# A change to a kernel

A Trainium2 kernel in Tile for eight cores. Each change is traced through the code before it is run; then its result is given, and at the end why.

## The inputs

From the reference program:

~~~python
D_MODEL = 1024
BATCH = 1
SEQ = 512
DEPTH = 1
CHUNK = 64
N_META = 16
QBLK = 128
SB_HEADS = 8
SB_HEAD_DIM = D_MODEL // SB_HEADS
DF_HEADS = 8
DF_HEAD_DIM = D_MODEL // (2 * DF_HEADS)
SB_W = SB_HEADS * SB_HEAD_DIM
DF_QK_W = DF_HEADS * 2 * DF_HEAD_DIM
DF_V_W = DF_HEADS * 2 * DF_HEAD_DIM
IN_W = 3 * SB_W + 2 * DF_QK_W + DF_V_W
D_FF = -(-(8 * D_MODEL) // (3 * 256)) * 256
EPS = 1e-6
kernel_name = 'hybrid_stickbreak_diffattn_block'
_drawn_inputs = setup_float32
def setup_float32(seed: int = 0) -> dict:
    key = jax.random.key(0)
    ks = jax.random.split(key, 20)
    f32 = jnp.float32
    nrm = lambda k, shape, scale: (jax.random.normal(k, shape, f32) * scale)
    gain = lambda k, shape: 1.0 + 0.05 * jax.random.normal(k, shape, f32)
    return {
        'x': jax.random.normal(ks[0], (BATCH, SEQ, D_MODEL), f32),
        'meta': nrm(ks[1], (N_META, D_MODEL), 1.0),
        'norm_mix_g': gain(ks[2], (DEPTH, D_MODEL)),
        'w_in': nrm(ks[3], (DEPTH, D_MODEL, IN_W), D_MODEL ** -0.5),
        'w_gate': nrm(ks[4], (DEPTH, D_MODEL, 2 * D_MODEL), D_MODEL ** -0.5),
        'b_gate': nrm(ks[5], (DEPTH, 2 * D_MODEL), 0.1),
        'lam_q1': nrm(ks[6], (DEPTH, DF_HEAD_DIM), 0.1),
        'lam_k1': nrm(ks[7], (DEPTH, DF_HEAD_DIM), 0.1),
        'lam_q2': nrm(ks[8], (DEPTH, DF_HEAD_DIM), 0.1),
        'lam_k2': nrm(ks[9], (DEPTH, DF_HEAD_DIM), 0.1),
        'subln_g': gain(ks[10], (DEPTH, 2 * DF_HEAD_DIM)),
        'w_br_sb': nrm(ks[11], (DEPTH, SB_W, D_MODEL), SB_W ** -0.5),
        'w_br_df': nrm(ks[12], (DEPTH, DF_V_W, D_MODEL), DF_V_W ** -0.5),
        'w_out': nrm(ks[13], (DEPTH, D_MODEL, D_MODEL), D_MODEL ** -0.5),
        'norm_ffn_g': gain(ks[14], (DEPTH, D_MODEL)),
        'w_ffn_gate': nrm(ks[15], (DEPTH, D_MODEL, D_FF), D_MODEL ** -0.5),
        'w_ffn_up': nrm(ks[16], (DEPTH, D_MODEL, D_FF), D_MODEL ** -0.5),
        'w_ffn_down': nrm(ks[17], (DEPTH, D_FF, D_MODEL), D_FF ** -0.5),
        'norm_final_g': gain(ks[18], (D_MODEL,)),
    }
def setup_float32(seed=0):
    import zlib
    import numpy as np
    out = dict(_drawn_inputs(seed))
    spreads = {}
    factors = {'lam_q1': 172.336, 'lam_k2': 200.0, 'lam_k1': 8.0}
    for name, (base, spread) in spreads.items():
        noise = np.random.default_rng([zlib.crc32(name.encode()), seed]).standard_normal(out[name].shape)
        drawn = base * np.exp(spread * noise) if base else spread * noise
        out[name] = __import__('jax').numpy.asarray(drawn.astype(out[name].dtype))
    for name, factor in factors.items():
        out[name] = (out[name] * factor).astype(out[name].dtype)
    return out
def setup_inputs():
    return {k: jnp.asarray(v).astype(jnp.bfloat16) for k, v in setup_float32(0).items()}
~~~

## The kernel

This version passes the check below. Lines that stand in the diff are not repeated here, as marked.

~~~python
from contextlib import ExitStack
import concourse.bass as bass
from concourse import mybir
from concourse.masks import make_identity
BF = mybir.dt.bfloat16
F32 = mybir.dt.float32
AF = mybir.ActivationFunctionType
ALU = mybir.AluOpType
AX = mybir.AxisListType
ENG = mybir.EngineType
ALL = ("core_a", "core_b", "hbm")
NEG = -1.0e30
EPS = 1e-6
LNEXP = "natural_log_exp_and_others"
def input_shard_spec():
    return {
        "w_gate": (None, None, ALL),
        "b_gate": (None, ALL),
        "w_ffn_gate": (None, None, ALL),
        "w_ffn_up": (None, None, ALL),
        "w_ffn_down": (None, ALL, None),
    }
def kernel(tc, ins, outs):
    nc = tc.nc
    V, S, G, T, Y = nc.vector, nc.scalar, nc.gpsimd, nc.tensor, nc.sync
    pid = nc.partition_id()
    x, meta = ins["x"], ins["meta"]
    HB = [(0, 128), (128, 128), (256, 96)]
# ... lines 29 to 49 stand in the diff
        wv = cp.tile([128, 8, 256], BF, name="wv", tag="u1")
        wgt = cp.tile([128, 8, 256], BF, name="wgt", tag="u2")
        w_in = {n: cp.tile([128, 8, 128], BF, name=f"w_{n}") for n in ("qs", "ks", "qd", "kd")}
        lamv = cp.tile([128, 4, 64], BF, name="lamv")
        def load_in(dst, s):
            Y.dma_start(out=dst, in_=ins["w_in"][0, :, bass.ds(pid * 128 + s * 1024, 128)].rearrange("(k p) c -> p k c", p=128))
        def load_full(name, tagged=None):
            t = cp.tile([128, 8, 1024], BF, name=f"w_{name}")
            for q in range(4):
                Y.dma_start(out=t[:, 2 * q:2 * q + 2, :],
                            in_=ins[name][0, 256 * q:256 * q + 256, :].rearrange("(k p) c -> p k c", p=128))
            return t
        with tc.manual_schedule(engines={ENG.SP}):
            Y.dma_start(out=xt[0][16:128, :], in_=x[0, 0:112, :])
            Y.dma_start(out=xt[0][0:16, :], in_=meta[:, :])
            Y.dma_start(out=vecs[0:8, :], in_=ins["norm_mix_g"][0].rearrange("(k p) -> k p", p=128))
            Y.dma_start(out=xt[1][:], in_=x[0, 112:240, :])
            Y.dma_start(out=xt[2][:], in_=x[0, 240:368, :])
            Y.dma_start(out=xt[3][:], in_=x[0, 368:496, :])
            Y.dma_start(out=xt[4][0:16, :], in_=x[0, 496:512, :])
            load_in(w_in["ks"][:], 1)
            load_in(w_in["qs"][:], 0)
            load_in(w_in["qd"][:], 3)
            load_in(w_in["kd"][:], 4)
            load_in(wv[:, :, 0:128], 2)
            load_in(wv[:, :, 128:256], 5)
            Y.dma_start(out=vecs[8:16, :], in_=ins["norm_ffn_g"][0].rearrange("(k p) -> k p", p=128))
            Y.dma_start(out=vecs[16:18, :], in_=ins["b_gate"][0].rearrange("(k p) -> k p", p=128))
            Y.dma_start(out=vecs[18:19, :], in_=ins["subln_g"][:, :])
            for i, n in enumerate(("lam_q1", "lam_k1", "lam_q2", "lam_k2")):
                Y.dma_start(out=lamv[:, i, :], in_=ins[n][0:1, :].to_broadcast([128, 64]))
# ... lines 81 to 90 stand in the diff
        idb = cp.tile([128, 128], BF, name="idb")
        make_identity(nc, idb[:])
        onesf = cp.tile([128, 128], F32, name="onesf")
        G.memset(onesf[:], 1.0)
        idf = cp.tile([128, 128], F32, name="idf")
        V.tensor_copy(idf[:], idb[:])
        epst = cp.tile([128, 1], F32, name="epst")
# ... lines 98 to 104 stand in the diff
        V.memset(ssq[:], 1.0)
        nones = cp.tile([128, 128], BF, name="nones")
        G.memset(nones[:], -1.0)
        ntri = cp.tile([128, 128], BF, name="ntri")
        G.affine_select(out=ntri[:], in_=nones[:], pattern=[[-1, 128]], compare_op=ALU.is_gt,
                        fill=0.0, base=0, channel_multiplier=1)
        zer = cp.tile([128, 144], BF, name="zer")
        G.memset(zer[:], 0.0)
        cmask = cp.tile([128, 144], BF, name="cmask")
        G.affine_select(out=cmask[:], in_=zer[:], pattern=[[1, 144]], compare_op=ALU.is_gt,
                        fill=NEG, base=0, channel_multiplier=-1)
        vv = cp.tile([128, 5, 256], BF, name="vv")
        G.memset(vv[:, 4, :], 0.0)
        ks = cp.tile([128, 640], BF, name="ks")
        G.memset(ks[:, 528:640], 0.0)
        stab = cp.tile([128, 8], F32, name="stab")
        for h in range(8):
            G.memset(stab[:, h:h + 1], 2.0 ** -(h + 1))
        slope = cp.tile([128, 1], F32, name="slope")
        G.tensor_copy(slope[:], stab[:, bass.ds(pid, 1)])
        qa = [cp.tile([128, 512], BF, name=f"qa{c}") for c in range(2)]
        ka = [cp.tile([128, 528], BF, name=f"ka{c}") for c in range(2)]
        G.memset(ka[0][64:128, :], 0.0)
        G.memset(ka[0][64:65, 256:512], 256.0)
        G.memset(ka[0][64:65, 512:528], 512.0)
        G.iota(ka[0][96:97, 0:512], pattern=[[0, 2], [1, 256]], base=0, channel_multiplier=0, allow_small_or_imprecise_dtypes=True)
        G.iota(ka[0][96:97, 512:528], pattern=[[1, 16]], base=0, channel_multiplier=0, allow_small_or_imprecise_dtypes=True)
        G.tensor_copy(ka[1][64:97, :], ka[0][64:97, :])
        for c in range(2):
            G.tensor_copy(qa[c][64:97, :], slope[64:97, 0:1].to_broadcast([33, 512]))
        dist = cp.tile([128, 128], F32, name="dist")
        G.iota(dist[:], pattern=[[1, 128]], base=0, channel_multiplier=-1, allow_small_or_imprecise_dtypes=True)
        G.tensor_scalar(dist[:], dist[:], 0.0, -2.0, op0=ALU.max, op1=ALU.mult)
        corr = cp.tile([128, 128], BF, name="corr")
        G.tensor_scalar(corr[:], dist[:], slope[:, 0:1], None, op0=ALU.mult)
        G.memset(corr[0:64, 64:128], NEG)
        onesb = cp.tile([128, 128], BF, name="onesb")
        G.memset(onesb[:], 1.0)
        G.memset(hbz[:], 0.0)
        G.memset(zsel[:], 0.0)
        emod = cp.tile([128, 16], F32, name="emod")
# ... lines 146 to 155 stand in the diff
        with tc.collective(
            replica_groups=[list(range(8))],
            shared_outs=[t[:] for t in (r_gate, r_sb, r_df, *r_hn, r_rs, *r_dn, r_y)],
            sems=15,
        ) as cc, tc.manual_schedule(engines={ENG.PE, ENG.Activation}):
            def send(i, out, in_, **kw):
                inc = cc.remote_dma_broadcast_einops(out, in_, remote_sem=cc.sems[i], **kw)
                cc.wait_inc(cc.sems[i], inc, acquire=[out])
            S.preload_act_table_set(LNEXP)
            xg = cp.tile([128, 8, 528], BF, name="xg", tag="u3")
            rstd = cp.tile([128, 5], F32, name="rstd")
            rbc = cp.tile([128, 528], F32, name="rbc")
            vt = cp.tile([128, 32], F32, name="vt")
# ... lines 169 to 177 stand in the diff
            V.tensor_copy(vtm[:], pv[:, 0:8])
            def nrow(i):
                return 128 if i < 4 else 16
            def x_stage(i):
                n = nrow(i)
                pt = bank((128, 8, 128), BF)
                for k in range(8):
                    T.transpose(pt[:, k, 0:n], xt[i][0:n, 128 * k:128 * k + 128], idb[0:n, 0:n])
                V.tensor_tensor(out=xg[:, :, 128 * i:128 * i + n], in0=pt[:, :, 0:n],
                                in1=vtm[:].unsqueeze(2).to_broadcast([128, 8, n]), op=ALU.mult)
                junk = wp.tile([128, 1024], BF, name="junk", tag="junk")
                S.activation(junk[0:n, :], xt[i][0:n, :], AF.Square, scale=1.0 / 32, accum_out=ssq[0:n, i:i + 1])
            def v_stage(i):
                n = nrow(i)
                pvv = bank((128, 256))
                for k in range(8):
                    T.matmul(pvv[0:n, :], lhsT=xg[:, k, 128 * i:128 * i + n], rhs=wv[:, k, :],
                             start=k == 0, stop=k == 7)
                V.tensor_scalar(vv[0:n, i, :], pvv[0:n, :], rstd[0:n, i:i + 1], None, op0=ALU.mult)
            for i in range(5):
                x_stage(i)
            rsqrt(rstd[:], ssq[:], 128)
            dg = cp.tile([128, 5, 128], F32, name="dg", tag="s_dn3")
            V.tensor_tensor(out=dg[:], in0=idf[:].unsqueeze(1).to_broadcast([128, 5, 128]),
                            in1=rstd[:].unsqueeze(2).to_broadcast([128, 5, 128]), op=ALU.mult)
            def proj(w, lo_, n):
                p = bank()
                for k in range(8):
                    T.matmul(p[:, 0:n], lhsT=w[:, k, :], rhs=xg[:, k, lo_:lo_ + n], start=k == 0, stop=k == 7)
# ... lines 207 to 219 stand in the diff
                V.tensor_tensor(out=ks[:, 264 * a:264 * a + 264], in0=pks[a][:, 0:264], in1=rbc[:, 264 * a:264 * a + 264], op=ALU.mult)
            V.scalar_tensor_tensor(out=qs[:], in0=pqs[:], scalar=128.0 ** -0.5, in1=rbc[:, 16:528], op0=ALU.mult, op1=ALU.mult)
            p = proj(w_in["qd"], 16, 512)
            for c in range(2):
# ... lines 224 to 232 stand in the diff
            la = [cp.tile([128, 512], F32, name=f"la{i}", tag=f"y{i}") for i in range(3)]
            aT = [cp.tile([128, 512], BF, name=f"aT{i}") for i in range(3)]
            width = [512, 416, 416]
            def zs(tiles, j, lo_=0):
                b, o = place[j]
                return tiles[b][:, o + lo_:o + 512 - q0[j]]
            for j in (1, 2, 3, 4, 0):
                n = 512 - q0[j]
                T.matmul(zs(zt, j), lhsT=ks[:, 128 * j:128 * j + 128], rhs=qs[:, q0[j]:512], start=j <= 2, stop=False, skip_group_check=True)
                b, o = place[j]
                m0, m = (16, 112) if j == 0 else (0, min(128, n))
                T.matmul(zt[b][:, o:o + m], lhsT=idb[:], rhs=cmask[:, m0:m0 + m], start=False, stop=True, skip_group_check=True)
            for b in (1, 2, 0):
                S.activation(spf[b][:, 0:width[b]], zt[b][:, 0:width[b]], AF.Softplus)
                V.tensor_copy(spb[b][:, 0:width[b]], spf[b][:, 0:width[b]])
            S.preload_act_table_set(LNEXP)
            for a in range(2):
                p = proj(w_in["kd"], 264 * a, 264)
                for c in range(2):
                    V.tensor_tensor(out=ka[c][0:64, 264 * a:264 * a + 264], in0=p[64 * c:64 * c + 64, 0:264],
                                    in1=rbc[64 * c:64 * c + 64, 264 * a:264 * a + 264], op=ALU.mult)
            T.transpose(pv[:], vecs[:], idb[0:32, 0:32])
            V.tensor_copy(vt[:], pv[:])
            gsub = cp.tile([128, 1], F32, name="gsub")
            V.tensor_scalar(gsub[:], vt[:, 18:19], 0.8, None, op0=ALU.mult)
            lsum = cp.tile([128, 2], F32, name="lsum")
            lj = wp.tile([128, 64], F32, name="lj")
            for c in range(2):
                V.scalar_tensor_tensor(out=lj[:], in0=lamv[:, 2 * c, :], scalar=1.0, in1=lamv[:, 2 * c + 1, :],
                                       op0=ALU.mult, op1=ALU.mult, accum_out=lsum[:, c:c + 1])
            lex = cp.tile([128, 2], F32, name="lex")
            S.activation(lex[:], lsum[:], AF.Exp)
            nlam = cp.tile([128, 1], F32, name="nlam")
            V.scalar_tensor_tensor(out=nlam[:], in0=lex[:, 1:2], scalar=-0.2, in1=lex[:, 0:1], op0=ALU.add, op1=ALU.subtract)
            s_df = cp.tile([128, 512], BF, name="s_df")
            st = [{} for _ in range(4)]
            def df_scores(i):
                n = 144 + 128 * i
# ... lines 271 to 287 stand in the diff
                st[i].update(n=n, n1=n1, sc=sc, rem=rem, nmx=nmx)
            def df_exp(i):
                s = st[i]
                n1, nmx, rem, sc = s["n1"], s["nmx"], s["rem"], s["sc"]
# ... lines 292 to 298 stand in the diff
            def df_norm(i):
                den = st[i]["den"]
                if i == 3:
                    V.tensor_tensor(out=den[:, 0:2], in0=den[:, 0:2], in1=den[:, 2:4], op=ALU.add)
                rd = wp.tile([128, 2], F32, name="rd")
                V.reciprocal(rd[:], den[:, 0:2])
                V.tensor_tensor(out=rd[:, 1:2], in0=rd[:, 1:2], in1=nlam[:], op=ALU.mult)
                dgs = wp.tile([128, 2, 128], BF, name="dgs")
                for c in range(2):
                    V.tensor_scalar(dgs[:, c, :], idb[:], rd[:, c:c + 1], None, op0=ALU.mult)
                st[i].update(dgs=dgs)
            def df_trans(i):
                df_norm(i)
                s = st[i]
                pe, dgs = s["pe"], s["dgs"]
                nt = i + 2
                wT = wp.tile([128, 5, 128], BF, name="wT")
                pw = bank((128, 4, 128))
                pw2 = bank((128, 128)) if nt == 5 else None
                for t in range(nt):
                    m = 128 if t < nt - 1 else 16
                    dst = pw[0:m, t, :] if t < 4 else pw2[0:m, :]
                    for c in range(2):
                        T.matmul(dst, lhsT=pe[:, c, 128 * t:128 * t + m], rhs=dgs[:, c, :], start=c == 0, stop=c == 1)
                nf = nt - 1
                V.tensor_copy(wT[:, 0:nf, :], pw[:, 0:nf, :])
                V.tensor_copy(wT[0:16, nf, :], pw[0:16, nf, :] if nf < 4 else pw2[0:16, :])
                s.update(wT=wT, nt=nt)
            def df_out(i):
                s = st[i]
                nt, wT = s["nt"], s["wT"]
                pod = bank((128, 128))
                for t in range(nt):
                    m = 128 if t < nt - 1 else 16
                    T.matmul(pod[:], lhsT=wT[0:m, t, :], rhs=vv[0:m, t, 128:256], start=t == 0, stop=t == nt - 1)
                oss = wp.tile([128, 2], F32, name="oss")
                oj = wp.tile([128, 128], F32, name="oj")
# ... lines 336 to 342 stand in the diff
                T.transpose(pot[:], st[i]["on"][:], idb[:])
                V.tensor_scalar(s_df[:, 128 * i:128 * i + 128], pot[:], gsub[:, 0:1], None, op0=ALU.mult)
            v_stage(0)
            df_scores(3)
            df_exp(3)
            for j in (1, 2, 3, 4, 0):
                for j2 in range(j, 5):
                    T.matmul(zs(zt, j, q0[j2] - q0[j]), lhsT=(ntri if j2 == j else nones)[:], rhs=zs(spb, j2),
                             start=False, stop=j2 == 4, skip_group_check=True)
            for b in (1, 2, 0):
                V.tensor_tensor(out=la[b][:, 0:width[b]], in0=zt[b][:, 0:width[b]], in1=spf[b][:, 0:width[b]], op=ALU.subtract)
                S.activation(aT[b][:, 0:width[b]], la[b][:, 0:width[b]], AF.Exp)
            v_stage(1)
            df_scores(2)
            df_exp(2)
# ... lines 358 to 372 stand in the diff
                if half == 0:
                    pgt[j] = bank()
                for k in range(4 * half, 4 * half + 4):
                    T.matmul(pgt[j][:], lhsT=wgt[:, k, 128 * j:128 * j + 128], rhs=xg[:, k, 16:528], start=k == 0, stop=k == 7, skip_group_check=True)
            def gate_fin(j):
                gt = wp.tile([128, 512], F32, name="gt", tag="gt")
                V.tensor_tensor(out=gt[:], in0=pgt[j][:], in1=rbc[:, 16:528], op=ALU.mult)
                V.tensor_scalar(gt[:], gt[:], bg[:, j:j + 1], -80.0, op0=ALU.add, op1=ALU.max)
                S.activation(gt[:], gt[:], AF.Exp, scale=-1.0)
                S.activation(gt[:], gt[:], AF.Ln, bias=onesf[:, 0:1])
# ... lines 383 to 456 stand in the diff
            with tc.issue_after(cc.last_trigger.ins):
# ... lines 458 to 473 stand in the diff
                    for k in range(4 * half, 4 * half + 4):
                        T.matmul(t[0:m, :], lhsT=w[:, k, o:o + m], rhs=r_hn[half][:, :, k % 4, :], start=k == 0, stop=k == 7, skip_group_check=True)
            for b in range(3):
                ffn(b, 0)
            rcol = cp.tile([128, 4], F32, name="rcol")
            rj = wp.tile([128, 8, 16], F32, name="rj", tag="gt")
            for i in range(4):
                V.scalar_tensor_tensor(out=rj[:], in0=r_rs[:, :, 16 * i:16 * i + 16], scalar=1.0,
                                       in1=idf[:].rearrange("p (r a) -> p r a", a=16), op0=ALU.mult, op1=ALU.mult,
                                       accum_out=rcol[:, i:i + 1])
            for b, (o, m) in enumerate(HB):
                ffn(b, 1)
                tg = wp.tile([128, 512], F32, name="tg", tag="gt")
                sg = wp.tile([128, 512], F32, name="sg", tag="pe", bufs=4)
                V.tensor_tensor(out=tg[0:m, :], in0=acc[b][0][0:m, :], in1=rs[0:m, :], op=ALU.mult)
                S.activation(sg[0:m, :], tg[0:m, :], AF.Silu)
                V.tensor_tensor(out=hid[0:m, b, :].rearrange("p (i r a) -> p r i a", r=8, a=16),
                                in0=acc[b][1][0:m, :].rearrange("p (r i a) -> p r i a", r=8, a=16),
                                in1=sg[0:m, :].rearrange("p (r i a) -> p r i a", r=8, a=16), op=ALU.mult)
            S.preload_act_table_set(LNEXP)
            V.memset(ssf[:], 0.0)
# ... lines 495 to 501 stand in the diff
                        T.matmul(pds[i][h][:], lhsT=hid[0:m, b, 128 * i:128 * i + 128], rhs=wfd[0:m, b, 512 * h:512 * h + 512],
                                 start=b == 0, stop=b == 2, skip_group_check=True)
            def exchange(i):
                s_dn = cp.tile([128, 2, 512], BF, name=f"s_dn{i}", tag=("u1", "u2", "v1", "v2")[i])
# ... lines 506 to 536 stand in the diff
            exchange(0)
            down(1, (2,))
# ... lines 539 to 556 stand in the diff
~~~

## The check

Each version is built for the chip and then run in the instruction-level simulator with its race detector on. The run must end, and the outputs must be finite and agree with the reference within bounds. A version can fail by a data race, a semaphore race, a deadlock, NaN or inf, wrong values, a read of memory that it has not written, or a refusal by the build. The simulator fills memory that was never written with NaN and refuses most reads of bytes that still belong to an earlier tile. Tile gives a tile its slot at its first write; tiles of one tag take their slots in the order in which the code first writes them, while other ready work may be reordered; a deadlock over slots is found when the kernel is built.

## Change 1, to the kernel above

~~~diff
--- before.py
+++ after.py
@@ -29,21 +29,19 @@
     with (
         tc.sbuf_pool(name="const", bufs=1) as cp,
         tc.sbuf_pool(name="work", bufs=2) as wp,
+        tc.psum_pool(name="ps", bufs=4) as pp,
     ):
-        psum = ExitStack()
-        pp = psum.enter_context(tc.psum_pool(name="ps", bufs=4))
-        pp2 = psum.enter_context(tc.psum_pool(name="ps2", bufs=2))
         def bank(shape=(128, 512), dt=F32):
             return pp.tile(list(shape), dt, name="bank", tag="bank")
-        def bank2(shape=(128, 2, 512), dt=F32):
-            return pp2.tile(list(shape), dt, name="bank2", tag="bank2")
+        def bankb(shape=(128, 512), dt=F32):
+            return pp.tile(list(shape), dt, name="bankb", tag="bankb")
         r_gate = cp.tile([128, 2, 8, 64], BF, name="r_gate")
         r_sb = cp.tile([128, 8, 64], BF, name="r_sb")
         r_df = cp.tile([128, 8, 64], BF, name="r_df")
         r_hn = [cp.tile([128, 8, 4, 64], BF, name=f"r_hn{h}") for h in range(2)]
         r_rs = cp.tile([128, 8, 64], F32, name="r_rs")
         r_dn = [cp.tile([128, 2, 512], BF, name=f"r_dn{i}") for i in range(4)]
-        r_y = cp.tile([128, 8, 512], BF, name="r_y")
+        r_y = cp.tile([128, 2, 8, 256], BF, name="r_y")
         xt = [cp.tile([128, 1024], BF, name=f"xt{i}") for i in range(5)]
         vecs = cp.tile([32, 128], BF, name="vecs")
         V.memset(vecs[:], 0.0)
@@ -81,10 +79,12 @@
             Y.dma_start(out=wgt[:], in_=ins["w_gate"][0].rearrange("(k p) c -> p k c", p=128))
             xo = cp.tile([64, 1024], BF, name="xo")
             Y.dma_start(out=xo[:], in_=x[0, bass.ds(pid * 64, 64), :])
-            gfin = cp.tile([32, 512], BF, name="gfin")
-            for h in range(2):
-                Y.dma_start(out=gfin[16 * h:16 * h + 16, :],
-                            in_=ins["norm_final_g"][512 * h:512 * h + 512].unsqueeze(0).to_broadcast([16, 512]))
+            gfin = cp.tile([64, 256], BF, name="gfin")
+            for q in range(2):
+                for h in range(2):
+                    o = 512 * h + 256 * q
+                    Y.dma_start(out=gfin[32 * q + 16 * h:32 * q + 16 * h + 16, :],
+                                in_=ins["norm_final_g"][o:o + 256].unsqueeze(0).to_broadcast([16, 256]))
             wbs = load_full("w_br_sb")
             wbd = load_full("w_br_df")
             wo = load_full("w_out")
@@ -98,7 +98,7 @@
         V.memset(epst[:], EPS)
         zsel = cp.tile([128, 2, 32], BF, name="zsel")
         hbz = cp.tile([128, 2, 4, 4, 32], BF, name="hbz")
-        ssf = cp.tile([32, 4], F32, name="ssf")
+        ssf = cp.tile([64, 4], F32, name="ssf")
         junkb = cp.tile([128, 512], BF, name="junkb")
         V.memset(junkb[:], 0.0)
         ssq = cp.tile([128, 5], F32, name="ssq")
@@ -146,10 +146,11 @@
         G.tensor_copy(emod[:], idf[:, 0:16])
         for r in range(1, 8):
             G.tensor_tensor(out=emod[:], in0=emod[:], in1=idf[:, 16 * r:16 * r + 16], op=ALU.add)
-        pair = cp.tile([32, 2, 16], F32, name="pair")
+        pair = cp.tile([64, 4, 16], F32, name="pair")
         for h in range(2):
             G.tensor_copy(zsel[:, h, 16 * h:16 * h + 16], emod[:])
-            G.tensor_scalar(pair[:, h, :], emod[0:32, :], 2.0 ** -10, None, op0=ALU.mult)
+        for g in range(4):
+            G.tensor_scalar(pair[:, g, :], emod[0:64, :], 2.0 ** -10, None, op0=ALU.mult)
         def rsqrt(out, in_, n):
             S.activation(out, in_, AF.Ln, bias=epst[0:n, 0:1])
             S.activation(out, out, AF.Exp, scale=-0.5)
@@ -169,9 +170,9 @@
             gmix, gffn, bg = vt[:, 0:8], vt[:, 8:16], vt[:, 16:18]
             vtm = cp.tile([128, 8], F32, name="vtm")
             def warm(n):
-                pw_ = bank2()
+                pw_ = bankb()
                 for _ in range(n):
-                    T.matmul(pw_[:, 0, :], lhsT=junkb[:, 0:128], rhs=junkb[:], start=True, stop=True)
+                    T.matmul(pw_[:], lhsT=junkb[:, 0:128], rhs=junkb[:], start=True, stop=True)
             warm(5)
             pv = bank((128, 32), BF)
             T.transpose(pv[:, 0:8], vecs[0:8, :], idb[0:8, 0:8])
@@ -207,13 +208,13 @@
                 return p
             qs = cp.tile([128, 512], BF, name="qs")
             pks = [proj(w_in["ks"], 264 * a, 264) for a in range(2)]
-            pr = bank2()
+            pr = [bankb(), bankb()]
             for i in range(5):
                 n = nrow(i)
-                T.matmul(pr[:, i // 4, 128 * (i % 4):128 * (i % 4) + n], lhsT=onesf[0:n, :], rhs=dg[0:n, i, 0:n], start=True, stop=True,
+                T.matmul(pr[i // 4][:, 128 * (i % 4):128 * (i % 4) + n], lhsT=onesf[0:n, :], rhs=dg[0:n, i, 0:n], start=True, stop=True,
                          skip_group_check=True)
-            S.copy(rbc[:, 0:512], pr[:, 0, :])
-            S.copy(rbc[:, 512:528], pr[:, 1, 0:16])
+            S.copy(rbc[:, 0:512], pr[0][:])
+            S.copy(rbc[:, 512:528], pr[1][:, 0:16])
             S.preload_act_table_set("softplus")
             pqs = proj(w_in["qs"], 16, 512)
             for a in range(2):
@@ -224,9 +225,7 @@
                 V.scalar_tensor_tensor(out=qa[c][0:64, :], in0=p[64 * c:64 * c + 64, :], scalar=0.125,
                                        in1=rbc[64 * c:64 * c + 64, 16:528], op0=ALU.mult, op1=ALU.mult)
             q0 = [0, 112, 240, 368, 496]
-            zt0 = bank()
-            zt12 = bank2()
-            zt = [zt0[:], zt12[:, 0, :], zt12[:, 1, :]]
+            zt = [bankb()[:] for _ in range(3)]
             place = [(0, 0), (1, 0), (2, 0), (2, 272), (1, 400)]
             spf = [cp.tile([128, 512], F32, name=f"spf{i}", tag=f"v{i}") for i in range(3)]
             spb = [cp.tile([128, 512], BF, name=f"spb{i}") for i in range(3)]
@@ -271,17 +270,18 @@
                 n1 = min(n, 512)
                 d0 = n - 128
                 dn = n1 - d0
-                sc = bank2()
+                sc = [bankb(), bankb()]
                 rem = bank((128, 2, 16)) if i == 3 else None
                 for c in range(2):
                     ql = qa[c][0:97, 128 * i:128 * i + 128]
-                    T.matmul(sc[:, c, 0:n1], lhsT=ql, rhs=ka[c][0:97, 0:n1], start=True, stop=False, skip_group_check=True)
-                    T.matmul(sc[:, c, d0:n1], lhsT=idb[:], rhs=corr[:, 0:dn], start=False, stop=True, skip_group_check=True)
+                    T.matmul(sc[c][:, 0:n1], lhsT=ql, rhs=ka[c][0:97, 0:n1], start=True, stop=False, skip_group_check=True)
+                    T.matmul(sc[c][:, d0:n1], lhsT=idb[:], rhs=corr[:, 0:dn], start=False, stop=True, skip_group_check=True)
                     if i == 3:
                         T.matmul(rem[:, c, :], lhsT=ql, rhs=ka[c][0:97, 512:528], start=True, stop=False, skip_group_check=True)
                         T.matmul(rem[:, c, :], lhsT=idb[:], rhs=corr[:, dn:128], start=False, stop=True, skip_group_check=True)
                 nmx = wp.tile([128, 4], F32, name="nmx", bufs=4)
-                V.tensor_reduce(out=nmx[:, 0:2], in_=sc[:, :, 0:n1], axis=AX.X, op=ALU.max, negate=True)
+                for c in range(2):
+                    V.tensor_reduce(out=nmx[:, c:c + 1], in_=sc[c][:, 0:n1], axis=AX.X, op=ALU.max, negate=True)
                 if i == 3:
                     V.tensor_reduce(out=nmx[:, 2:4], in_=rem[:], axis=AX.X, op=ALU.max, negate=True)
                     V.tensor_tensor(out=nmx[:, 0:2], in0=nmx[:, 0:2], in1=nmx[:, 2:4], op=ALU.min)
@@ -292,7 +292,7 @@
                 pe = wp.tile([128, 2, 528], BF, name="pe", tag="pe", bufs=4)
                 den = wp.tile([128, 4], F32, name="den", bufs=4)
                 for c in range(2):
-                    S.activation(pe[:, c, 0:n1], sc[:, c, 0:n1], AF.Exp, bias=nmx[:, c:c + 1], accum_out=den[:, c:c + 1])
+                    S.activation(pe[:, c, 0:n1], sc[c][:, 0:n1], AF.Exp, bias=nmx[:, c:c + 1], accum_out=den[:, c:c + 1])
                     if i == 3:
                         S.activation(pe[:, c, 512:528], rem[:, c, :], AF.Exp, bias=nmx[:, c:c + 1], accum_out=den[:, 2 + c:3 + c])
                 s.update(pe=pe, den=den)
@@ -336,7 +336,7 @@
                 S.activation(oj[:], pod[:], AF.Square, scale=128.0 ** -0.5, accum_out=oss[:, 0:1])
                 rsqrt(oss[:, 1:2], oss[:, 0:1], 128)
                 on = wp.tile([128, 128], BF, name="on")
-                V.tensor_scalar(on[:], pod[:], oss[:, 1:2], None, op0=ALU.mult)
+                S.activation(on[:], pod[:], AF.Copy, scale=oss[:, 1:2])
                 s.update(on=on)
             def df_fin(i):
                 pot = bank((128, 128), BF)
@@ -358,15 +358,6 @@
             v_stage(2)
             v_stage(3)
             v_stage(4)
-            df_scores(1)
-            df_exp(1)
-            df_trans(3)
-            po = bank()
-            for j in range(5):
-                T.matmul(po[:, q0[j]:512], lhsT=vv[:, j, 0:128], rhs=zs(aT, j), start=j == 0, stop=j == 4, skip_group_check=True)
-            s_sb = cp.tile([128, 512], BF, name="s_sb")
-            V.tensor_copy(s_sb[:], po[:])
-            send(0, r_sb[:], s_sb[:].rearrange("p (s t) -> p s t", s=8), rearrange="R p S t -> S p R t")
             s_gate = [cp.tile([128, 8, 64], BF, name=f"s_gate{j}") for j in range(2)]
             pgt = {}
             def gate_proj(j, half):
@@ -383,74 +374,86 @@
                 S.activation(s_gate[j][:], gt[:].rearrange("p (s t) -> p s t", s=8), AF.Exp, scale=-1.0)
             def gate_send(j):
                 send((2, 14)[j], r_gate[:, j, :, :], s_gate[j][:], rearrange="R p S t -> S p R t")
+            df_scores(1)
+            df_exp(1)
+            gate_proj(0, 0)
+            gate_proj(0, 1)
+            df_trans(3)
+            po = bank()
+            for j in range(5):
+                T.matmul(po[:, q0[j]:512], lhsT=vv[:, j, 0:128], rhs=zs(aT, j), start=j == 0, stop=j == 4, skip_group_check=True)
+            s_sb = cp.tile([128, 512], BF, name="s_sb")
+            V.tensor_copy(s_sb[:], po[:])
+            send(0, r_sb[:], s_sb[:].rearrange("p (s t) -> p s t", s=8), rearrange="R p S t -> S p R t")
             df_scores(0)
             df_exp(0)
             df_out(3)
             df_trans(2)
-            gate_proj(0, 0)
-            gate_proj(0, 1)
-            df_fin(3)
+            gate_fin(0)
+            gate_send(0)
+            gate_proj(1, 0)
             df_out(2)
             df_trans(1)
-            gate_fin(0)
-            gate_send(0)
+            gate_proj(1, 1)
+            df_fin(3)
+            df_out(1)
             df_trans(0)
-            df_out(1)
+            gate_fin(1)
+            gate_send(1)
             df_fin(2)
-            gate_proj(1, 0)
             df_out(0)
-            gate_proj(1, 1)
             df_fin(1)
-            gate_fin(1)
             def branch(py, w, r, ms):
                 for m in ms:
                     for k in range(8):
                         T.matmul(py[:, m % py.shape[1], :], lhsT=w[:, k, 128 * m:128 * m + 128], rhs=r[:, k, :], start=k == 0, stop=k == 7)
             pys = bank((128, 8, 64))
-            branch(pys, wbs, r_sb, range(4))
+            branch(pys, wbs, r_sb, range(8))
             df_fin(0)
             send(1, r_df[:], s_df[:].rearrange("p (s t) -> p s t", s=8), rearrange="R p S t -> S p R t")
-            gate_send(1)
             with tc.issue_after(cc.last_trigger.ins):
                 wfg = cp.tile([128, 8, 352], BF, name="wfg")
                 G.dma_start(out=wfg[:], in_=ins["w_ffn_gate"][0].rearrange("(k p) c -> p k c", p=128))
                 wfu = cp.tile([128, 8, 352], BF, name="wfu")
                 G.dma_start(out=wfu[:], in_=ins["w_ffn_up"][0].rearrange("(k p) c -> p k c", p=128))
-            branch(pys, wbs, r_sb, range(4, 8))
-            ph = bank((128, 8, 64))
+            dve = ExitStack()
+            dve.enter_context(tc.manual_schedule(engines={ENG.DVE}))
+            ph = [bank((128, 4, 64)) for _ in range(2)]
             for m in range(8):
-                T.matmul(ph[:, m, :], lhsT=xo[:, 128 * m:128 * m + 128], rhs=idb[0:64, 0:64], start=m == 0, stop=False, skip_group_check=True)
+                T.matmul(ph[m // 4][:, m % 4, :], lhsT=xo[:, 128 * m:128 * m + 128], rhs=idb[0:64, 0:64], start=m % 4 == 0, stop=False, skip_group_check=True)
+            warm(3)
             mg0 = cp.tile([128, 8, 64], F32, name="mg0", tag="v0")
             V.tensor_tensor(out=mg0[:].rearrange("p (r j) t -> p r j t", j=2), in0=r_gate[:, :, 0:4, :].rearrange("p j r t -> p r j t"),
                             in1=pys[:].rearrange("p (r j) t -> p r j t", j=2), op=ALU.mult)
             mb = cp.tile([128, 8, 64], BF, name="mb")
             for h in range(2):
                 hs = slice(4 * h, 4 * h + 4)
-                pyd = bank((128, 4, 64))
+                pyd = bankb((128, 4, 64))
                 branch(pyd, wbd, r_df, range(4 * h, 4 * h + 4))
                 mg1 = wp.tile([128, 4, 64], F32, name="mg1")
                 V.tensor_tensor(out=mg1[:].rearrange("p (r j) t -> p r j t", j=2),
                                 in0=r_gate[:, :, 4 + 2 * h:6 + 2 * h, :].rearrange("p j r t -> p r j t"),
                                 in1=pyd[:].rearrange("p (r j) t -> p r j t", j=2), op=ALU.mult)
                 V.tensor_tensor(out=mb[:, hs, :], in0=mg0[:, hs, :], in1=mg1[:], op=ALU.add)
-            for k in range(4):
-                for m in range(8):
-                    T.matmul(ph[:, m, :], lhsT=wo[:, k, 128 * m:128 * m + 128], rhs=mb[:, k, :], start=False, stop=False, skip_group_check=True)
+            def out_proj(ms, ks_):
+                for m in ms:
+                    for k in ks_:
+                        T.matmul(ph[m // 4][:, m % 4, :], lhsT=wo[:, k, 128 * m:128 * m + 128], rhs=mb[:, k, :], start=False, stop=k == 7, skip_group_check=True)
+            out_proj(range(8), range(4))
             s_hn = [cp.tile([128, 4, 64], BF, name=f"s_hn{h}") for h in range(2)]
             hsq = cp.tile([128, 8, 64], BF, name="hsq")
-            pss = bank((128, 64))
+            pss = bankb((128, 64))
             for h in range(2):
                 hs = slice(4 * h, 4 * h + 4)
-                for m in range(4 * h, 4 * h + 4):
-                    for k in range(4, 8):
-                        T.matmul(ph[:, m, :], lhsT=wo[:, k, 128 * m:128 * m + 128], rhs=mb[:, k, :], start=False, stop=k == 7, skip_group_check=True)
-                V.tensor_tensor(out=s_hn[h][:], in0=ph[:, hs, :], in1=gffn[:, hs].unsqueeze(2).to_broadcast([128, 4, 64]), op=ALU.mult)
+                out_proj(range(4 * h, 4 * h + 4), range(4, 8))
+                V.tensor_tensor(out=s_hn[h][:], in0=ph[h][:], in1=gffn[:, hs].unsqueeze(2).to_broadcast([128, 4, 64]), op=ALU.mult)
                 send(3 + h, r_hn[h][:], s_hn[h][:], repeat="R p k t -> S p R k t")
-                S.activation(hsq[:, hs, :], ph[:, hs, :], AF.Square, scale=1.0 / 32)
-            warm(4)
+                S.activation(hsq[:, hs, :], ph[h][:], AF.Square, scale=1.0 / 32)
+            for h in range(2):
+                V.tensor_copy(hbz[:, h, :, :, 16 * h:16 * h + 16], ph[h][:].rearrange("p k (i a) -> p k i a", a=16))
+            warm(2)
             for k in range(8):
                 T.matmul(pss[:], lhsT=onesb[:], rhs=hsq[:, k, :], start=k == 0, stop=k == 7)
-            warm(4)
             hr = cp.tile([128, 64], F32, name="hr")
             rsqrt(hr[:], pss[:], 128)
             send(5, r_rs[:], hr[:], repeat="R p t -> S p R t")
@@ -458,16 +461,20 @@
                 wfd = cp.tile([128, 3, 1024], BF, name="wfd")
                 G.dma_start(out=wfd[:, 0:2, :], in_=ins["w_ffn_down"][0, 0:256, :].rearrange("(k p) c -> p k c", p=128))
                 G.dma_start(out=wfd[0:96, 2, :], in_=ins["w_ffn_down"][0, 256:352, :])
+            S.preload_act_table(AF.Silu)
+            prs = bank()
             for h in range(2):
-                V.tensor_copy(hbz[:, h, :, :, 16 * h:16 * h + 16], ph[:, 4 * h:4 * h + 4, :].rearrange("p k (i a) -> p k i a", a=16))
-            S.preload_act_table(AF.Silu)
-            psum.close()
-            pp = psum.enter_context(tc.psum_pool(name="ps3", bufs=8))
+                for k in range(4):
+                    T.matmul(prs[:, 128 * k:128 * k + 128], lhsT=hbz[:, h, k, :, :].rearrange("p i a -> p (i a)"), rhs=idb[:],
+                             start=h == 0 and k == 0, stop=h == 1, skip_group_check=True)
+            res = cp.tile([128, 512], BF, name="res")
+            V.tensor_copy(res[:], prs[:])
             hid = cp.tile([128, 3, 512], BF, name="hid", tag="u3")
             rs = r_rs[:].rearrange("p r t -> p (r t)")
             acc = []
             for b in range(3):
-                acc.append((bank()[:], bank()[:]))
+                f = bankb if b < 2 else bank
+                acc.append((f()[:], f()[:]))
             def ffn(b, half):
                 o, m = HB[b]
                 for w, t in zip((wfg, wfu), acc[b]):
@@ -495,7 +502,8 @@
             pds = {}
             def down(i, bs):
                 if i not in pds:
-                    pds[i] = (bank(), bank())
+                    f = bank if i == 0 else bankb
+                    pds[i] = (f(), f())
                 for h in range(2):
                     for b in bs:
                         o, m = HB[b]
@@ -506,31 +514,31 @@
                 V.tensor_scalar(s_dn[:, 0, :], pds[i][0][:], rcol[:, i:i + 1], None, op0=ALU.mult)
                 S.activation(s_dn[:, 1, :], pds[i][1][:], AF.Copy, scale=rcol[:, i:i + 1])
                 send(6 + i, r_dn[i][:], s_dn[:], rearrange="R (S a) h f -> S (R a) h f")
-            s_y = cp.tile([128, 512], BF, name="s_y")
-            ov = outs[0][0].rearrange("(r i a) (h f) -> i h a r f", i=4, a=16, h=2)
+            s_y = cp.tile([128, 2, 256], BF, name="s_y")
+            ov = outs[0][0].rearrange("(r i a) (h q f) -> i q h a r f", i=4, a=16, h=2, q=2)
             pf = []
-            def residual(i):
-                pf.append(bank())
-                for h in range(2):
-                    for k in range(4):
-                        T.matmul(pf[i][0:32, 128 * k:128 * k + 128], lhsT=hbz[:, h, k, i, :], rhs=idb[:],
-                                 start=h == 0 and k == 0, stop=False, skip_group_check=True)
             def final_sum(i):
-                p = pf[i][0:32, :]
-                for h in range(2):
-                    T.matmul(p, lhsT=zsel[:, h, :], rhs=r_dn[i][:, h, :], start=False, stop=h == 1, skip_group_check=True)
-                fj = wp.tile([32, 512], BF, name="fj", tag="gt")
-                S.activation(fj[:], p, AF.Square, accum_out=ssf[:, i:i + 1])
+                pf.append(bank((64, 256)))
+                for q in range(2):
+                    p = pf[i][32 * q:32 * q + 32, :]
+                    cs = slice(256 * q, 256 * q + 256)
+                    T.matmul(p, lhsT=idb[:, 32 * i:32 * i + 32], rhs=res[:, cs], start=True, stop=False, skip_group_check=True)
+                    for h in range(2):
+                        T.matmul(p, lhsT=zsel[:, h, :], rhs=r_dn[i][:, h, cs], start=False, stop=h == 1, skip_group_check=True)
+                fj = wp.tile([64, 256], BF, name="fj", tag="gt")
+                S.activation(fj[:], pf[i][:], AF.Square, accum_out=ssf[:, i:i + 1])
             def final_out(i):
-                pr_ = slice(32 * i, 32 * i + 32)
-                pq = bank((32, 1))
-                T.matmul(pq[:], lhsT=pair[:].rearrange("p h a -> p (h a)"), rhs=ssf[:, i:i + 1], start=True, stop=True)
-                rf = wp.tile([32, 1], F32, name="rf")
-                rsqrt(rf[:], pq[:], 32)
-                V.scalar_tensor_tensor(out=s_y[pr_, :], in0=pf[i][0:32, :], scalar=rf[:, 0:1], in1=gfin[:], op0=ALU.mult, op1=ALU.mult)
-                send(10 + i, r_y[pr_, :, :], s_y[pr_, :], repeat="R p f -> S p R f")
-                for h in range(2):
-                    Y.dma_start(out=ov[i, h], in_=r_y[32 * i + 16 * h:32 * i + 16 * h + 16, :, :])
+                pr_ = slice(64 * (i % 2), 64 * (i % 2) + 64)
+                pq = bankb((64, 1))
+                T.matmul(pq[:], lhsT=pair[:].rearrange("p g a -> p (g a)"), rhs=ssf[:, i:i + 1], start=True, stop=True)
+                rf = wp.tile([64, 1], F32, name="rf")
+                rsqrt(rf[:], pq[:], 64)
+                V.scalar_tensor_tensor(out=s_y[pr_, i // 2, :], in0=pf[i][:], scalar=rf[:, 0:1], in1=gfin[:], op0=ALU.mult, op1=ALU.mult)
+                send(10 + i, r_y[pr_, i // 2, :, :], s_y[pr_, i // 2, :], repeat="R p f -> S p R f")
+                for q in range(2):
+                    for h in range(2):
+                        p0 = 64 * (i % 2) + 32 * q + 16 * h
+                        (Y if h == 0 or i < 2 else S).dma_start(out=ov[i, q, h], in_=r_y[p0:p0 + 16, i // 2, :, :])
             down(0, (0, 1))
             down(1, (0, 1))
             down(0, (2,))
@@ -539,18 +547,14 @@
             exchange(1)
             down(2, (0, 1, 2))
             exchange(2)
-            residual(0)
             final_sum(0)
             down(3, (0, 1, 2))
             exchange(3)
-            residual(1)
             final_sum(1)
             final_out(0)
-            residual(2)
             final_sum(2)
             final_out(1)
-            residual(3)
             final_out(2)
             final_sum(3)
             final_out(3)
-            psum.close()
+            dve.close()
~~~

### Trace

1. The diff in order.
 - PSUM pools: `ps` (tag `bank`, 4 slots) stays. `ps2` (tag `bank2`, 2 slots of two banks) goes, and tag `bankb` joins `ps`. `r_y` is reshaped.
 - `gfin` is [64,256], `ssf` [64,4] and `pair` [64,4,16].
 - `warm` takes `bankb`. `pr` is two `bankb` tiles. `zt` is three `bankb` tiles, where it was one `bank` and one `bank2`.
 - `df_scores`: `sc` is two `bankb` tiles and the reduce is split per c. `df_exp` reads `sc[c]`.
 - `df_out`: `on` moves to ScalarE.
 - The gate, df and branch calls are reordered. VectorE is put under `manual_schedule`. `ph` is split into two `bank` tiles.
 - `pyd` and `pss` take `bankb`. A new `prs`/`res` replaces `residual`. `ps3` is gone, and `acc` and `pds` are spread over both tags.
 - `final_sum`, `final_out`, `s_y` and the output DMAs work in quarters of 64 partitions.

2. Bank total. `pp` has `bufs=4`, and slots are per tag. `bank` default (128,512) F32 is 512 × 4 = 2048 bytes, one bank; so is `bankb`. 4 + 4 = 8 banks, all of PSUM, as the Trainium skill's PSUM page counts them. Before: 4 + 2 × 2 = 8. The pool fits, but `bankb` has exactly four slots.

3. `bankb` before the scores. `warm(5)` takes one tile with no reader, free after its matmuls. `pr[0]` and `pr[1]` are read by `S.copy(rbc[:, 0:512], pr[0][:])` and `S.copy(rbc[:, 512:528], pr[1][:, 0:16])`, then free. These three precede `zt` and depend on nothing later, so they close.

4. `bankb` for `zt`. `zt = [bankb()[:] for _ in range(3)]`. First writes come in the loop `for j in (1, 2, 3, 4, 0)`: j=1 writes `zt[1]` (place (1,0)), j=2 writes `zt[2]`, j=3 writes `zt[2]` at 272, j=4 writes `zt[1]` at 400, and j=0 writes `zt[0]`. Three slots are held. The softplus activations read them but are not the last accesses: after `df_exp(3)` come `T.matmul(zs(zt, j, q0[j2] - q0[j]), lhsT=(ntri ...` and then `V.tensor_tensor(out=la[b]..., in0=zt[b]...`. Only after the `la` reads can any `zt` slot be released.

5. Next `bankb` first writes. The printed calls after `zt` are the `kd` projection (`proj` uses `bank()`), `pv` (`bank`), then `v_stage(0)` (`bank`), `df_scores(3)`, `df_exp(3)`, and only then the `ntri`/`nones` matmuls. In `df_scores(3)`, n = 144 + 384 = 528, n1 = 512, and `sc = [bankb(), bankb()]`. The c=0 matmul writes `sc[0]` and takes the fourth slot. The c=1 matmul writes `sc[1]` and needs a fifth. Live: `zt[1]`, `zt[2]`, `zt[0]`, `sc[0]`.

6. Can `sc[0]` be released before `sc[1]` is written? Its last reader is `S.activation(pe[:, 0, 0:n1], sc[0]..., bias=nmx[:, 0:1])`. For i = 3, that bias comes from `V.tensor_tensor(out=nmx[:, 0:2], in0=nmx[:, 0:2], in1=nmx[:, 2:4], op=ALU.min)`, which reads `nmx[:, 1:2]`, written by the reduce of `sc[1][:, 0:n1]`. It also reads `nmx[:, 2:4]`, reduced from all of `rem`, whose c=1 half is written by matmuls after those of `sc[1]`. So `sc[0]` waits for `sc[1]`.

7. Can a `zt` slot be released first? The `la` read of each `zt[b]` waits for the second group of matmuls into it. Those stand after `df_scores(3)` in the code. The region is `tc.manual_schedule(engines={ENG.PE, ENG.Activation})`, so TensorE keeps the written order. The matmul into `sc[1]` stands ahead of every matmul that would finish a `zt`. The cycle: `sc[1]` slot → release of a `zt` or `sc[0]` → TensorE instructions behind the `sc[1]` matmul, or values from `sc[1]` itself.

8. Could an unseen line break the cycle? The omitted lines near here would have to move the `ntri` loop or release a `zt` early, yet both loops and the calls are printed. More `bankb` users would only add pressure. Before the change, `zt0` was in `bank` and `zt12` in one of the two `bank2` slots, leaving the other for `sc`: 1 + 1 = 2 slots. Now 3 + 2 = 5 against 4. The count is a real overrun, reached while building the schedule.

9. `bank` tag in the same stretch: `pv`, the `kd` projections, `pvv` and `rem` use four slots with prompt releases by VectorE copies. No further cycle is seen.

10. Remaining places, slots. `acc` b<2 takes four `bankb`, after `pyd` and `pss` are read; b=2 takes two `bank`. `prs` is released by `V.tensor_copy(res[:], prs[:])`. `pds[0]` takes two `bank`; `pds[1]` takes `bankb` once the Silu and `hid` reads free `acc[0]`. `pf` 0 to 3 need at most four `bank`. These close.

11. Accumulation in `prs` and `pf`. In `prs` the first matmul alone has `start`, clearing the bank's bits; k = 1 to 3 then overwrite and h = 1 adds. In `pf[i]`, q=0 writes partitions 0-31 and q=1 writes 32-63: different quadrants, so the second `start` leaves the first's bits alone. `ph[m // 4]` starts at `m % 4 == 0`, one group opening per bank; later columns overwrite on clear bits. All close.

12. Final values. `pair` is 2^-10 where the partitions agree modulo 16, 64 × 64 in all, so `pq` sums four 256-wide squares and divides by 1024: right. `gfin` rows 32q+16h hold gain `512*h + 256*q`, matching `ov`'s `(h q f)`. `s_y` and `r_y` at `64*(i%2)`, `i//2` do not overlap for i = 0 to 3. `lhsT=idb[:, 32*i:32*i+32]` picks rows 32i of `res`, whose row order is `(i a)` with a over both halves. These close.

13. `on` by `S.activation(..., AF.Copy, scale=oss[:, 1:2])`: a per-partition scale is a legal operand, and the PSUM source is readable by ScalarE. It closes.

14. Weighing: the only fault found is the slot cycle of steps 5 to 7. It does not depend on timing, because TensorE order is pinned and tiles of one tag are first written in code order. It is met at build, before any value exists. The forecast is a deadlock over the `bankb` slots: three `zt` and `sc[0]` hold all four while `sc[1]` of `df_scores(3)` waits. The remaining doubt is whether the builder's manual order leaves some freedom that the printed code does not show.

Verdict before the run: it deadlocks (chance of passing: 5 in 100).

### Result

The version deadlocked.

~~~text
concourse.bass_interp.DeadlockException: Deadlock detected!
Tile bankb_476 (needed by I-482, InstMatmult from kernel.py::277) is waiting for a slot of tag 'bankb' (without tag= or offset=, a tile's tag is its name) of pool 'ps' (bufs=4); all of that tag's slots are held by bankb_398, bankb_399, bankb_400, bankb_475.
If the tiles on a line above must be live at the same time, raise bufs= for their tag or give some of them another tag.
Core 0, ins I-483, InstMatmult from kernel.py::278 deadlocked waiting for instruction I-482, InstMatmult from kernel.py::277 to start in instruction I-483
Core 0, ins I-484, InstMatmult from kernel.py::280 deadlocked waiting for instruction I-483, InstMatmult from kernel.py::278 to start in instruction I-484
Core 0, ins I-485, InstMatmult from kernel.py::281 deadlocked waiting for instruction I-484, InstMatmult from kernel.py::280 to start in instruction I-485
Core 0, ins I-488, InstTensorReduce from kernel.py::284 deadlocked waiting for instruction I-483, InstMatmult from kernel.py::278 to complete in instruction I-488
Core 0, ins I-488, InstTensorReduce from kernel.py::284 deadlocked waiting for instruction I-482, InstMatmult from kernel.py::277 to complete in instruction I-488
Core 0, ins I-489, InstTensorReduce from kernel.py::286 deadlocked waiting for instruction I-485, InstMatmult from kernel.py::281 to complete in instruction I-489
Core 0, ins I-490, InstTensorTensor from kernel.py::287 deadlocked waiting for instruction I-488, InstTensorReduce from kernel.py::284 to complete in instruction I-490
Core 0, ins I-490, InstTensorTensor from kernel.py::287 deadlocked waiting for instruction I-489, InstTensorReduce from kernel.py::286 to complete in instruction I-490
Core 0, ins I-493, InstActivation from kernel.py::295 deadlocked waiting for instruction I-490, InstTensorTensor from kernel.py::287 to complete in instruction I-493
Core 0, ins I-494, InstActivation from kernel.py::297 deadlocked waiting for instruction I-490
~~~

## Trying a fix

Steps 5 to 7 found this: bankb_398 to bankb_400 are the three `zt` tiles, bankb_475 is `sc[0]`, and bankb_476 is `sc[1]`, needed by I-482. One slot must come free; moving `zt[0]` back to tag `bank` restores its old place and leaves the `sc` split intact.

~~~diff
--- before.py
+++ after.py
@@ -226,5 +226,5 @@
                                        in1=rbc[64 * c:64 * c + 64, 16:528], op0=ALU.mult, op1=ALU.mult)
             q0 = [0, 112, 240, 368, 496]
-            zt = [bankb()[:] for _ in range(3)]
+            zt = [bank()[:], bankb()[:], bankb()[:]]
             place = [(0, 0), (1, 0), (2, 0), (2, 272), (1, 400)]
             spf = [cp.tile([128, 512], F32, name=f"spf{i}", tag=f"v{i}") for i in range(3)]
~~~

Two `zt` and two `sc` tiles now fill the four `bankb` slots exactly. In `bank`, `zt[0]` stands beside at most `pv` and two `kd` projections, then beside `pvv` and `rem`: four and three of four, as before the change. PSUM stays at eight banks. The later slot counts also close; the remaining risk is a hidden second fault in the reordered gate stretch, the VectorE order or the quartered output. Chance of passing: 85 in 100.

The patched version passed the check.

The patched version passed, which confirms the slot count and the later slots of the reordered code; it was not run on a chip. The patch cures the fault for the check. It gives up a `bank` slot, held by `zt[0]` until its `la` read, and a third of the move of `zt` to `bankb`. The forecast's "at most `pv` and two `kd` projections" is false: nothing orders the `qa` reads of the `qd` tile `p` before `zt[0]` is written. Its "three" is not a bound either: nothing orders the copy out of `pv` before `rem` is written. The total still cannot pass four, since a later tile waits for a slot.

## Why change 1 failed

The deciding rule is in the check's own text: a tile takes its slot at its first write, and the message adds that it waits while all slots of its tag are held. A fixed TensorE order then turns a wait for a later matmul into a cycle, and `sc[0]` cannot end it, since its release needs values from `sc[1]` itself. The old kernel was protected by its split: `zt0` in `bank`, `zt12` in one `bank2` slot, and the other `bank2` slot for `sc`.

On a chip. The build stops while the instructions are being ordered, so no program exists and nothing reaches a chip.

The trace in hindsight. The forecast of a deadlock was right, and steps 5 to 7 decided it.

Step 9 is false in "with prompt releases by VectorE copies". `rem` is last read on ScalarE, by `S.activation(pe[:, c, 512:528], rem[:, c, :], AF.Exp, ...`, behind the minimum into `nmx[:, 0:2]`. `pv` has held its slot since the much earlier `T.transpose(pv[:, 0:8], ...`. The two `kd` tiles `p` are read by multiplies, not copies.

Step 10 is false in "once the Silu and `hid` reads free `acc[0]`". The Silu reads `tg`, which is in SBUF; `acc[b][0]` is read by `V.tensor_tensor(out=tg[0:m, :], in0=acc[b][0][0:m, :], ...`, and the `hid` multiply reads `acc[b][1]`.

The result settles step 14's doubt about hidden freedom in the order. Step 8 speaks of omitted lines, but every mark in the kernel says that its lines stand in the diff, so no line near here was unseen. That the patched version passed agrees with step 14, which found no other fault.

To carry over. When PSUM tiles are moved between tags under a fixed TensorE order, count for each tag the tiles that still have a read or a write to come at each first write. Where they fill the slots, check whether every release depends on the waiting matmul or on one placed behind it.
